# A change to a kernel

A Trainium2 kernel in raw Bass. Each change is traced through the code before it is run; then its result is given, and at the end why.

## The inputs

From the reference program:

~~~python
D_MODEL = 1024
BATCH = 1
SEQ = 256
DEPTH = 1
MOBA_HEAD_DIM = 64
MOBA_HEADS = (D_MODEL // 2) // MOBA_HEAD_DIM
MOBA_WIDTH = MOBA_HEADS * MOBA_HEAD_DIM
MOBA_BLOCK = 256
MOBA_TOPK = 3
Q_BLOCK = 128
GLA_HEADS = 4
GLA_VAL_DIM = (D_MODEL // 2) // GLA_HEADS
GLA_KEY_DIM = GLA_VAL_DIM // 2
GLA_VWIDTH = GLA_HEADS * GLA_VAL_DIM
GLA_KWIDTH = GLA_HEADS * GLA_KEY_DIM
GLA_GATE_RANK = 16
GLA_GATE_TAU = 16.0
GLA_CHUNK = 64
MIX_WIDTH = MOBA_WIDTH + GLA_VWIDTH
IN_COLS = 3 * MOBA_WIDTH + 2 * GLA_KWIDTH + 2 * GLA_VWIDTH + GLA_GATE_RANK
D_FF = 256 * ((8 * D_MODEL // 3 + 255) // 256)
CONV_WIDTH = 3
ROPE_THETA = 10000.0
EPS = 1e-6
CHUNK = 64
D_FF_2 = 2816
FFN_RES_WEIGHT = 0.5
ADA_SUBLAYERS = 3
ADA_WIDTH = ADA_SUBLAYERS * 3 * D_MODEL
MLA_HEADS = 8
MLA_Q_RANK = 256
MLA_KV_RANK = 128
MLA_NOPE = 64
MLA_ROPE = 32
MLA_V = 64
CA_HEADS = 8
CA_HEAD_DIM = 64
CA_LEFT_CHUNKS = 8
CA_BAND = CA_LEFT_CHUNKS + 1
MAX_REL_DIST = 256
CA_WIDTH = CA_HEADS * CA_HEAD_DIM
def setup_inputs(seed=0):
    out = dict(first_inputs(seed))
    for name, value in second_inputs(seed + 1).items():
        if name != "x":
            out[name + "_2"] = value
    return out
def setup_inputs(seed=0):
    import zlib
    import numpy as np
    out = dict(_drawn_inputs(seed))
    spreads = {}
    factors = {'attn_norm_g': 2.708,
     'b_gate': 3.076,
     'gla_norm_g': 6.217,
     'ffn_norm_g': 3.948,
     'conv_b': 3.994,
     'final_norm_g': 2.769,
     'mla_q_norm_2': 8.0,
     'mla_kv_norm_2': 3.218,
     'rel_bias_2': 4.312,
     'ffn2_norm_2': 3.782}
    for name, (base, spread) in spreads.items():
        noise = np.random.default_rng([zlib.crc32(name.encode()), seed]).standard_normal(out[name].shape)
        drawn = base * np.exp(spread * noise) if base else spread * noise
        out[name] = __import__('jax').numpy.asarray(drawn.astype(out[name].dtype))
    for name, factor in factors.items():
        out[name] = (out[name] * factor).astype(out[name].dtype)
    return out
~~~

## The kernel

This version passes the check below. Parts that the changes do not touch are left out, as marked.

~~~python
from contextlib import ExitStack
import numpy as np
import concourse.bass as bass
from concourse import mybir
P = 128
D = 1024
S = 256
KC = D // P
DFF = 2816
FT = DFF // P
HALF = 1024
NSLOT = 4
# ... lines 13 to 18 stand in the diff
C_OUT1 = C_IN1 + 12
C_UP = [C_OUT1 + 4, 0, 0]
C_DN = [C_UP[0] + FT, 0, 0]
C_UP[1] = C_DN[0] + FT // 2
C_DN[1] = C_UP[1] + FT
C_IN2 = C_DN[1] + FT // 2
C_UQ = C_IN2 + 6
C_UV = C_IN2 + 7
C_CAV = C_IN2 + 8
C_GATE = C_IN2 + 10
C_BR = C_IN2 + 18
C_OUT2 = C_BR + 4
C_UP[2] = C_OUT2 + 4
# ... lines 32 to 49 left out
def build(nc, w, ada_w, x_in, cols_in, tab_in, gmask_in, glr_in, gup_in, bias_in, c_in, pos_in, out):
# ... lines 51 to 57 left out
    with ExitStack() as ctx:
        sb = lambda name, shape, dt=F32: ctx.enter_context(nc.sbuf_tensor(name, shape, dt))
        sem = lambda name: ctx.enter_context(nc.semaphore(name))
        raw = sb("raw", [P, NSLOT, HALF])
        w_hi = sb("w_hi", [P, NSLOT, HALF], F32R)
        w_lo = sb("w_lo", [P, NSLOT, HALF], F32R)
        X = sb("X", [P, KC, S])
        xn = sb("xn", [P, KC, S])
        xh = sb("xh", [P, KC, S], F32R)
        xl = sb("xl", [P, KC, S], F32R)
        rstd = sb("rstd", [P, S])
        sd = sb("sd", [P, 2, S])
# ... lines 70 to 74 left out
        mod = sb("mod", [P, 3, 24])
        modA = sb("modA", [P, 3, KC])
# ... lines 77 to 98 left out
        b1 = phase([("qT", [P, 4, S], F32), ("kz", [P, 2, 4, S], F32), ("mv", [P, 2, 512], F32),
                    ("gv", [P, 2, 512], F32), ("gq", [P, 2, S], F32), ("gkz", [P, 2, 2, S], F32),
                    ("gr", [P, 4, S], F32), ("G", [P, 2, S], F32), ("E", [P, 2, 2, S], F32),
                    ("QL", [P, 2, 2, S], F32), ("KL", [P, 2, 2, 2, S], F32), ("AT0", [P, 4, S], F32),
                    ("AT1", [P, 4, P], F32), ("og", [P, 4, S], F32), ("qraw", [P, 2, 2 * S], F32),
                    ("rt", [P, 2, 2 * S], F32), ("glr", [P, S], F32), ("w_glr", [P, 128], F32),
# ... lines 105 to 115 left out
        ps = ctx.enter_context(nc.psum_tensor("ps", [P, 8, 512], F32))
        x_landed = [sem(f"x_landed{i}") for i in range(4)]
# ... lines 118 to 121 left out
        hi_ready, lo_ready, half_used = sem("hi_ready"), sem("lo_ready"), sem("half_used")
        bank_free = [sem("bank0_free"), sem("bank1_free")]
        mean_ready, consts_ready, pool_zero = sem("mean_ready"), sem("consts_ready"), sem("pool_zero")
        resid_done, sq_done, ss_done, sd_done, rstd_done, eps_mixed = map(
            sem, ("resid_done", "sq_done", "ss_done", "sd_done", "rstd_done", "eps_mixed"))
        xt_ready, xh_ready, xl_ready = map(sem, ("xt_ready", "xh_ready", "xl_ready"))
        own_act, own_dve, own_pool = sem("own_act"), sem("own_dve"), sem("own_pool")
        cv_base, cv_gate, cv_own, sg_done, av_done, ah_done, act_ready, down_full = map(
            sem, ("cv_base", "cv_gate", "cv_own", "sg_done", "av_done", "ah_done", "act_ready", "down_full"))
# ... lines 131 to 135 left out
        lv_d, lv_e, lv_q, lv_k, lv_full, lv_copied = map(sem, ("lv_d", "lv_e", "lv_q", "lv_k", "lv_full", "lv_copied"))
        go_full, go_sq, go_ss, go_sd, gr_silu, go_v, yg_hi, yg_ready = map(
            sem, ("go_full", "go_sq", "go_ss", "go_sd", "gr_silu", "go_v", "yg_hi", "yg_ready"))
# ... lines 139 to 142 left out
        pe_rot, pe_done, br_used, br_done, mh_ready, ml_ready, bm_ready = map(
            sem, ("pe_rot", "pe_done", "br_used", "br_done", "mh_ready", "ml_ready", "bm_ready"))
# ... lines 145 to 150 left out
        def over(ap, n):
            return ap.unsqueeze(1).to_broadcast([ap.shape[0], n, ap.shape[1]])
        def slot(h):
# ... lines 154 to 159 stand in the diff
            def mark(self, ins):
                ins.then_inc(self.s, 1)
                self.n += 1
            def wait(self):
                self.eng.wait_ge(self.s, self.n)
        def bank_use(c):
            other = [(d, 4 if d in (C_OUT1, C_OUT2) else FT // 2) for d in DOWN] + [(C_BR, 4)]
            return c - sum(n for d, n in other if c > d) + 4 * (c > C_UQ) + (c > C_UV)
# ... lines 168 to 170 left out
        def _(sp):
            def load(h, k):
                sp.dma_start(raw[:, k, :], w[h, :, :] if isinstance(h, int) else w[ds(h, 1), :, :].rearrange("a p n -> (a p) n")).then_inc(raw_landed[k], 16)
            for p in range(4):
                sp.dma_start(pair(X, p), x_in[:, 2 * p:2 * p + 2, :]).then_inc(x_landed[p], 16)
            for k in range(NSLOT):
                load(k, k)
            with sp.Fori(1, NHALF // NSLOT) as i:
                for k in range(NSLOT):
                    sp.wait_ge(lo_ready, i * NSLOT + (k - NSLOT + 1))
                    load(i * NSLOT + k, k)
            for h in range(NHALF // NSLOT * NSLOT, NHALF):
# ... lines 183 to 189 stand in the diff
        def _(pool):
            own = Own(pool, own_pool)
            for j, n in enumerate((D, 256, 128)):
# ... lines 193 to 196 left out
            own.mark(pool.memset(ident[:, :], 0.0))
            own.wait()
# ... lines 199 to 205 left out
            for l in range(LEVELS + 1):
# ... lines 207 to 211 left out
                for par in range(2):
                    ins = pool.tensor_tensor(b1["KL"][:, l % 2, par, :, :], b1["gkz"][:, par, :, :], b1["E"][:, l % 2, :, :], ALU.mult)
                ins.then_inc(lv_k, 1)
            def load_ada(n, k):
                src = ada_w[n, :, :] if isinstance(n, int) else ada_w[ds(n, 1), :, :].rearrange("a p n -> (a p) n")
                pool.dma_start(ada_raw[:, k, :], src).then_inc(ada_landed[k], 16)
# ... lines 218 to 246 left out
            pool.wait_ge(half_used, 2 * C_IN2)
# ... lines 248 to 252 left out
            for h in range(8):
                ins = pool.tensor_tensor(b2["bm"][:, h, :], b2["bm"][:, h, :], table("chunked", S), ALU.add)
            ins.then_inc(bm_ready, 1)
        @block.tensor
        def _(pe):
            def three(o, lh, ll, rh, rl, start, stop):
                pe.matmul(o, lh, rh, start=start, stop=False, skip_group_check=True)
                pe.matmul(o, lh, rl, start=False, stop=False, skip_group_check=True)
                return pe.matmul(o, ll, rh, start=False, stop=stop, skip_group_check=True)
            def keep_clock(bank, n):
                for _ in range(n):
                    pe.matmul(ps[:, bank, 0:3 * P], mean[:, 0, :], mean[:, :, :].rearrange("p a n -> p (a n)"), start=True, stop=True)
            def chunk(c, i=0, x_wait=None, tokens_out=False, halves=(0, 1), idle=0):
                ah, al = xh, xl
                u = bank_use(c)
                b = u % 2
                if halves[0] == 0 and not (isinstance(i, int) and u + 2 * i < 2):
                    pe.wait_ge(bank_free[b], u // 2 + i)
                keep_clock(b, idle)
                for half in halves:
                    h = 2 * c + half
# ... lines 274 to 282 stand in the diff
                            if tokens_out:
                                a = slice(f * P, f * P + P)
                                wcol = slice(k * 256, k * 256 + 256)
                                o = ps[:, b, f * 256:f * 256 + 256]
                                pe.matmul(o, ah[:, kc, a], w_hi[:, slot(h), wcol], start=first and f == 0, stop=False, skip_group_check=True)
                                pe.matmul(o, al[:, kc, a], w_hi[:, slot(h), wcol], start=False, stop=False, skip_group_check=True)
                                m = pe.matmul(o, ah[:, kc, a], w_lo[:, slot(h), wcol], start=False, stop=last, skip_group_check=True)
                            else:
                                wc = slice(k * 256 + f * P, k * 256 + f * P + P)
# ... lines 292 to 304 stand in the diff
                if g >= 2:
                    pe.wait_ge(at_y, g - 1)
                t4 = g % 4
                for hh in range(2):
                    h = 2 * t4 + hh
                    for (o, qs, n) in ((ps[:, a, hh * P:hh * P + P], 0, P), (ps[:, a + 1, hh * S:hh * S + S], P, S)):
                        m = pe.matmul(o, q[:, t4, qs:qs + P], kz[:, hh, t4, 0:n], start=True, stop=pe_q is None)
                        if pe_q is not None:
                            m = pe.matmul(o, pe_q[:, h // 4, qs:qs + P], pe_k[:, h % 4, 0:n], start=False, stop=True)
# ... lines 314 to 338 left out
            def level(l):
                if l <= LEVELS:
# ... lines 341 to 347 stand in the diff
                    bank = 2 + i
                    before = {0: n - 2, 1: n - 2}[i] if l <= LEVELS else (15 - 1 if i == 0 else 13)
# ... lines 350 to 356 stand in the diff
                chunk(c0 + 1)
                with pe.Fori(0, FT // 2 - 1) as i:
                    for v in range(2):
                        chunk(c0 + 2 + v, i=i)
            def down_half(h, rh, rl, i=0, start=False):
# ... lines 362 to 391 stand in the diff
                down_half(h0, act_hi[:, 0, :], act_lo[:, 0, :], start=True)
                down_half(h0 + 1, act_hi[:, 1, :], act_lo[:, 1, :])
# ... lines 394 to 397 left out
                pe.wait_ge(act_ready, FT * f + FT)
                for k in (18, 19):
# ... lines 400 to 409 stand in the diff
            m.then_inc(glr_done, 1)
            chunk(1)
            pe.wait_ge(glr_sb, 1)
            for ht in range(2):
                m = pe.matmul(ps[:, 3, ht * S:ht * S + S], b1["w_gup"][:, ht * P:ht * P + P], b1["glr"][:, :], start=ht == 0, stop=True, skip_group_check=True)
            m.then_inc(gup_done, 1)
            chunk(2)
            chunk(3)
# ... lines 418 to 437 left out
            for g in range(4):
# ... lines 439 to 445 left out
                else:
                    pe.wait_ge(lv_copied, 17)
# ... lines 448 to 463 left out
                                  start=True, stop=True).then_inc(go_ss, 1)
                att_o(g, b1["pt1"], b1["mv"])
# ... lines 466 to 482 stand in the diff
            for j in range(3):
                m = pe.matmul(ps[:, 2, (j // 2) * S:(j // 2) * S + S], mean[:, 1 + j // 2, :], b2["latsq"][:, j, :],
                              start=j == 0, stop=j >= 1, skip_group_check=True)
            m.then_inc(lat_ss, 1)
            chunk(C_IN2 + 3)
            evacuated(pe, bank_use(C_IN2 + 1))
            pe.matmul(ps[:, 3, 0:S], table("perm32", P), b2["kpr"][:, :], start=True, stop=True).then_inc(pe_rot, 1)
            chunk(C_IN2 + 4)
# ... lines 491 to 494 left out
            for j in range(5):
                u = bank_use(C_UQ) + j
                pe.wait_ge(bank_free[u % 2], u // 2)
                for f in range(2):
                    o = ps[:, u % 2, f * S:f * S + S]
                    if j < 3:
                        wc = slice((2 * j + f) * P, (2 * j + f) * P + P)
                        three(o, w_hi[:, slot(h), wc], w_lo[:, slot(h), wc], b2["cqh"][:, 0, :], b2["cql"][:, 0, :], f == 0, False)
                        m = three(o, w_hi[:, slot(h + 1), wc], w_lo[:, slot(h + 1), wc], b2["cqh"][:, 1, :], b2["cql"][:, 1, :], False, True)
                    else:
                        s_ = slot(h + j - 3)
                        wc = slice(768 + f * P, 768 + f * P + P)
# ... lines 507 to 538 left out
            for c in range(8):
# ... lines 540 to 544 left out
                chunk(C_GATE + c, halves=(1,))
# ... lines 546 to 548 left out
                o2(g)
            for n in range(4):
# ... lines 551 to 557 stand in the diff
                    pe.wait_ge(br_used, 2 * (n - 1))
                for half in range(2):
                    h = 2 * c + half
                    pe.wait_ge(lo_ready, h + 1)
                    for k in range(2):
# ... lines 563 to 569 stand in the diff
                if k % 2 == 0:
                    pe.wait_ge(ml_ready, k // 2 + 1)
# ... lines 572 to 578 stand in the diff
            own = Own(act, own_act)
            f = nc.scalar.activation
# ... lines 581 to 585 left out
            act.dma_start(b1["gmask"][:, :, :], gmask_in).then_inc(gmask_landed, 16)
            def hi(c, i=0, halves=(0, 1)):
                for half in halves:
                    h = 2 * c + half
                    act.wait_ge(raw_landed[slot(h)], (i + (h // NSLOT + 1)) * 16)
                    if not (isinstance(i, int) and h + 4 * i < NSLOT):
# ... lines 592 to 622 stand in the diff
            def bank2(b):
                return ps[:, b, :].rearrange("p (a n) -> p a n", a=2)
# ... lines 625 to 635 left out
            def att_pt(g, pt):
                act.wait_ge(at_t, g + 1)
                f(pt[:, g % 2, 0:512], ps[:, 5 + 2 * (g % 2), :], ACT.Copy).then_inc(at_p0, 1)
            def att_yh(g, yh, k):
                act.wait_ge(at_o, g + 1)
                f(yh[:, k, :], ps[:, 4 + 2 * (g % 2), 256:512], ACT.Copy).then_inc(at_yh, 1)
# ... lines 642 to 644 left out
            def level_e(l):
                act.wait_ge(lv_d, l + 1)
                own.mark(f(b1["E"][:, l % 2, :, :], b1["E"][:, l % 2, :, :], ACT.Abs))
                own.wait()
                f(b1["E"][:, l % 2, :, :], b1["E"][:, l % 2, :, :], ACT.Exp, scale=-1.0 / 16).then_inc(lv_e, 1)
# ... lines 650 to 682 left out
            def ffn_up(fi, c0, ada=None):
                conv = fi == 0
                hi(c0 + 1)
                for j in range(2):
                    up_step(conv, fi, c0 + j, j)
                    if fi == 0 and j == 0:
                        gain_means()
                    if ada is not None:
                        ada_sum(ada, j)
                with act.Fori(0, FT // 2 - 1) as i:
                    for v in range(2):
                        up_step(conv, fi, c0 + 2 + v, 2 + v, i=i)
                        if ada is not None:
                            ada_sum(ada, 2 + v, i * 2)
# ... lines 697 to 756 left out
            for g in range(4):
# ... lines 758 to 765 left out
                if g == 3:
                    for j in range(2):
                        act.wait_ge(go_full, j + 1)
                        f(b1["og"][:, 2 * j:2 * j + 2, :], bank2(2 + j), ACT.Copy)
                        f(b1["g_sd"][:, 2 * j:2 * j + 2, :], bank2(2 + j), ACT.Square).then_inc(go_sq, 1)
                    for j in range(2):
                        act.wait_ge(go_ss, j + 1)
                        f(b1["g_sd"][:, 2 * j:2 * j + 2, :], bank2(2 + j), ACT.Sqrt, bias=epsc[:, 0:1]).then_inc(go_sd, 1)
# ... lines 774 to 783 left out
            for j in range(2):
                act.wait_ge(go_v, j + 1)
                f(b1["yh1"][:, 4 + 2 * j:6 + 2 * j, :], b1["og"][:, 2 * j:2 * j + 2, :], ACT.Copy).then_inc(yg_hi, 1)
# ... lines 787 to 790 left out
            squares(0)
            root(1)
            norm_hi(1)
            act.wait_ge(c_landed, 16)
# ... lines 795 to 808 stand in the diff
            b = full(C_IN2)
            f(b2["lat"][:, 0:2, :], bank2(b), ACT.Copy)
            f(b2["latsq"][:, 0:2, :], bank2(b), ACT.Square).then_inc(bank_free[b], 1)
            hi(C_IN2 + 2)
            b = full(C_IN2 + 1)
            f(b2["lat"][:, 2, :], ps[:, b, 0:S], ACT.Copy)
            f(b2["latsq"][:, 2, :], ps[:, b, 0:S], ACT.Square).then_inc(lat_sq, 1)
            f(b2["kpr"][:, :], ps[:, b, S:2 * S], ACT.Copy).then_inc(bank_free[b], 1)
            hi(C_IN2 + 3)
            b = full(C_IN2 + 2)
            f(b2["caq"][:, 0:2, :], bank2(b), ACT.Copy).then_inc(bank_free[b], 1)
            act.wait_ge(lat_ss, 1)
            f(b2["l_sd"][:, :, :], bank2(2), ACT.Sqrt, bias=epsc[:, 0:1]).then_inc(lat_sd, 1)
            hi(C_IN2 + 4)
            b = full(C_IN2 + 3)
            f(b2["caq"][:, 2:4, :], bank2(b), ACT.Copy).then_inc(bank_free[b], 1)
            act.wait_ge(lat_v, 1)
            f(b2["cqh"][:, :, :], b2["lat"][:, :, :], ACT.Copy).then_inc(lat_hi, 1)
# ... lines 827 to 847 left out
            for j in range(2):
# ... lines 849 to 853 left out
                f(b2["v2"][:, j, :], ps[:, b, :], ACT.Copy).then_inc(bank_free[b], 1)
# ... lines 855 to 859 left out
            for c in range(8):
# ... lines 861 to 868 left out
                f(b2["th"][:, 2 * c:2 * c + 2, :], bank2(b), ACT.Tanh, scale=0.5).then_inc(bank_free[b], 1)
            for c in range(4):
                hi(C_BR + c + 1)
            for p in range(4):
                act.wait_ge(br_done, p + 1)
                f(pair(xh, p), pair(xn, p), ACT.Copy).then_inc(mh_ready, 1)
                if p == 1:
# ... lines 876 to 887 stand in the diff
            own = Own(dve, own_dve)
            v = nc.vector
            def lo(c, i=0, halves=(0, 1)):
                for half in halves:
                    h = 2 * c + half
                    dve.wait_ge(hi_ready, h + 1 + 4 * i)
                    v.tensor_tensor(w_lo[:, slot(h), :], raw[:, slot(h), :], w_hi[:, slot(h), :].bitcast(F32), ALU.subtract).then_inc(lo_ready, 1)
            def rstd_of(n, k=0):
                dve.wait_ge(sd_done, n + 1)
                v.reciprocal(rstd[:, :], sd[:, k, :]).then_inc(rstd_done, 1)
                dve.wait_ge(rstd_done, n + 1)
            def norm_plain(n, m, gain):
# ... lines 900 to 915 stand in the diff
                    for k in (2 * p, 2 * p + 1):
                        ins = v.scalar_tensor_tensor(out=X[:, k, :], in0=X[:, k, :], scalar=col(gain, k), in1=rstd[:, :], op0=ALU.mult, op1=ALU.mult)
                    ins.then_inc(resid_done, 1)
            def norm_mod(n, m, sub, twice=False):
                if twice:
# ... lines 921 to 937 stand in the diff
                    v.scalar_tensor_tensor(out=X[:, k, :], in0=X[:, k, :], scalar=col("fin1_g", k), in1=rstd[:, :], op0=ALU.mult, op1=ALU.mult)
            def full(c):
                dve.wait_ge(half_used, 2 * c + 2)
                return bank_use(c) % 2
            def out_down(n, c0, gate=None, start=1):
                for c in range(start, 4):
                    lo(c0 + c)
# ... lines 945 to 964 stand in the diff
                c1, c2 = 6.28125, 0.0019340515136718750
                c3 = 2 * np.pi - c1 - c2
# ... lines 967 to 969 left out
                own.mark(v.tensor_copy(ang, pos[:, :]))
                own.wait()
                own.mark(v.tensor_scalar(ang, ang, col("freq"), None, ALU.mult))
                own.wait()
                for j, off in enumerate((0.0, 0.25)):
                    own.mark(v.tensor_scalar(kf, ang, float(1 / (2 * np.pi)), off, ALU.mult, ALU.add))
                    own.wait()
                    own.mark(v.tensor_scalar(kf, kf, magic, None, ALU.add))
                    own.wait()
                    own.mark(v.tensor_scalar(kf, kf, magic, None, ALU.subtract))
                    own.wait()
                    r = tr[:, j, :]
                    own.mark(v.scalar_tensor_tensor(out=r, in0=kf, scalar=-c1, in1=ang, op0=ALU.mult, op1=ALU.add))
                    own.wait()
                    own.mark(v.scalar_tensor_tensor(out=r, in0=kf, scalar=-c2, in1=r, op0=ALU.mult, op1=ALU.add))
                    own.wait()
                    own.mark(v.scalar_tensor_tensor(out=r, in0=kf, scalar=-float(c3), in1=r, op0=ALU.mult, op1=ALU.add))
                    own.wait()
                    if j:
                        own.mark(v.tensor_scalar(r, r, float(np.pi / 2), None, ALU.add))
                        own.wait()
                    ins = v.tensor_scalar(r, r, 3.1415925, -3.1415925, ALU.min, ALU.max)
                ins.then_inc(trig_red, 1)
            def rope(c):
# ... lines 994 to 999 left out
                two = lambda ap: ap.rearrange("p (a n) -> p a n", a=2)
# ... lines 1001 to 1006 left out
                else:
                    dve.wait_ge(pool_zero, 3)
                    for par in range(2):
                        a = slice(64 * par, 64 * par + 64)
                        ins = v.tensor_tensor(b1["kz"][a, par, 2 * (c - 4):2 * (c - 3), :], two(rt[a, 0, :]), two(rt[a, 1, :]), ALU.add)
                    ins.then_inc(rope_done, 1)
            def att_mask(g, sm, st, scale, mask):
# ... lines 1014 to 1023 left out
                own.wait()
                v.tensor_reduce(s[:, 0:2], s0, AX.X, ALU.max, negate=True)
                v.tensor_reduce(s[:, 2:4], s1, AX.X, ALU.max, negate=True).then_inc(at_m, 1)
            def att_norm(g, sm, st):
# ... lines 1028 to 1030 left out
                own.wait()
# ... lines 1032 to 1038 left out
            def att_y(g, yh, yl, k):
                dve.wait_ge(at_yh, g + 1)
                v.tensor_tensor(yl[:, k, :], ps[:, 4 + 2 * (g % 2), 256:512], yh[:, k, :].bitcast(F32), ALU.subtract).then_inc(at_y, 1)
            causal = lambda a, b: over(table("causal", S)[:, a:b], 2)
            chunked = lambda a, b: over(table("chunked", S)[:, a:b], 2)
            def level_d(l):
                if l >= 2:
                    dve.wait_ge(lv_k, l - 1)
                    dve.wait_ge(lv_q, l - 1)
                p = 1 << l
                G = b1["G"][:, :, :].rearrange("p a (m q) -> p (a m) q", q=2 * p)
                E = b1["E"][:, l % 2, :, :].rearrange("p a (m q) -> p (a m) q", q=2 * p)
                ref = G[:, :, p - 1:p].to_broadcast([P, 2 * S // (2 * p), 2 * p])
                v.tensor_tensor(E, G, ref, ALU.subtract).then_inc(lv_d, 1)
            def level_q(l):
# ... lines 1054 to 1060 stand in the diff
                    dve.wait_ge(gmask_landed, 16)
                for i in range(1 if l == LEVELS else 2):
                    n = 2 * l + i if l <= LEVELS else 2 * LEVELS + 1 + i
# ... lines 1064 to 1075 stand in the diff
                vv = j % 2
                n = FT * fi + j + 1 + 2 * i
                if conv:
                    dve.wait_ge(cv_base, n)
                    src = lambda t2, k: ps[:, b, t2 * S:t2 * S + S - k]
                    tap = lambda t2, k: cols[:, ds(i * 2 + (COL["conv_w"] + 44 * (2 - k) + j + FT * t2), 1)]
                    y = lambda t2, k: cv[:, vv, t2, k:S]
                    for t2 in range(2):
                        v.scalar_tensor_tensor(out=y(t2, 1), in0=src(t2, 1), scalar=tap(t2, 1), in1=y(t2, 1), op0=ALU.mult, op1=ALU.add).then_inc(cv_own, 1)
                    for t2 in range(2):
                        dve.wait_ge(cv_own, 3 * (j + 1) + 6 * i - 2 + t2)
                        ins = v.scalar_tensor_tensor(out=y(t2, 2), in0=src(t2, 2), scalar=tap(t2, 2), in1=y(t2, 2), op0=ALU.mult, op1=ALU.add)
# ... lines 1088 to 1091 left out
                    v.tensor_tensor(av[:, vv, :], sg[:, vv, :], cv[:, vv, 1, :], ALU.mult).then_inc(cv_own, 1)
                    lo(c + 2, i=i, halves=(1,))
                    dve.wait_ge(cv_own, 3 * (j + 1) + 6 * i)
                else:
# ... lines 1096 to 1098 left out
                    v.tensor_tensor(av[:, vv, :], sg[:, vv, :], ps[:, b, S:2 * S], ALU.mult).then_inc(bank_free[b], 1)
# ... lines 1100 to 1106 left out
            def ffn_up(fi, c0, residual=None):
                conv = fi == 0
                lo(c0 + 1)
                for j in range(2):
                    up_step(conv, fi, c0 + j, j)
                    if j == 0 and residual:
                        residual()
                with dve.Fori(0, FT // 2 - 1) as i:
                    for vv in range(2):
                        up_step(conv, fi, c0 + 2 + vv, 2 + vv, i=i)
# ... lines 1117 to 1147 left out
            own.mark(v.scalar_tensor_tensor(out=b1["E"][:, 0, :, :], in0=b1["QL"][:, 0, :, :], scalar=0.0, in1=b1["KL"][:, 0, 1, :, :],
                                            op0=ALU.min, op1=ALU.subtract))
# ... lines 1150 to 1205 left out
            for j in range(2):
# ... lines 1207 to 1214 left out
                for h in (2 * j, 2 * j + 1):
                    ins = v.scalar_tensor_tensor(out=b1["og"][:, h, :], in0=b1["og"][:, h, :], scalar=col("gla_g", h), in1=b1["g_sd"][:, h, :],
# ... lines 1217 to 1237 left out
            for j in range(3):
                ins = v.scalar_tensor_tensor(out=lat[:, j, :], in0=lat[:, j, :], scalar=col("q_g", j) if j < 2 else col("kv_g"),
# ... lines 1240 to 1250 left out
            for j in range(4):
                a = slice(32 * j, 32 * j + 32)
                ins = v.tensor_tensor(b2["kpz"][a, j, :], b2["rt2"][a, 0:S], b2["rt2"][a, S:2 * S], ALU.add)
# ... lines 1254 to 1261 left out
            two = lambda ap: ap.rearrange("p (a n) -> p a n", a=2)
# ... lines 1263 to 1265 left out
            v.tensor_tensor(b2["qpe"][:, :, :], two(b2["qpr"][:, :]), two(b2["rt2"][:, :]), ALU.add).then_inc(pe_done, 1)
# ... lines 1267 to 1287 left out
            def merge_lo(p):
                dve.wait_ge(mh_ready, p + 1)
                v.tensor_tensor(pair(xl, p), pair(xn, p), pair(xh, p).bitcast(F32), ALU.subtract).then_inc(ml_ready, 1)
            for n in range(4):
                c, br, cc = C_BR + n, n // 2, n % 2
                lo(c + 1)
                dve.wait_ge(half_used, 2 * c + 2)
                for f2 in range(2):
# ... lines 1296 to 1302 stand in the diff
                if n == 2:
                    merge_lo(0)
# ... lines 1305 to 1307 left out
            out_down(3, C_OUT2, gate=1)
            norm_mod(5, 4, 2)
            ffn_up(2, C_UP[2])
# ... lines 1311 to 1386 left out
def kernel(**inputs):
# ... lines 1388 to 1390 left out
    tab, gmask = _constants()
# ... lines 1392 to 1408 left out
~~~

## The check

Each version is built for the chip and then run in the instruction-level simulator with its race detector on. The run must end, and the outputs must be finite and agree with the reference within bounds. A version can fail by a data race, a semaphore race, a deadlock, NaN or inf, wrong values, a read of memory that it has not written, or a refusal by the build. The simulator fills memory that was never written with NaN and refuses most reads of bytes that still belong to an earlier tile.

## Change 1, to the kernel above

~~~diff
--- before.py
+++ after.py
@@ -13,6 +13,8 @@
 EPS = 1e-6
 NEG = -1e30
 IDLE = 6
+DONE = [(0, 2), (2, 2), (4, 2), (6, 1), (7, 1)]
+NEXT = [(0, 1), (1, 1), (2, 2), (4, 2), (6, 2)]
 LEVELS = 7
 NADA = 72
 C_IN1 = 0
@@ -154,6 +156,16 @@
             return h % NSLOT
         def pair(a, p):
             return a[:, 2 * p:2 * p + 2, :]
+        def tiles(a, k):
+            return a[:, k[0]:k[0] + k[1], :]
+        def later(a, l):
+            if l >= LEVELS:
+                return a
+            if len(a.shape) == 2:
+                return a.rearrange("p (m two q) -> p m two q", two=2, q=1 << l)[:, :, 1, :]
+            return a.rearrange("p h (m two q) -> p h m two q", two=2, q=1 << l)[:, :, :, 1, :]
+        def down_out(ft):
+            return ps[:, 4 + ft // 2, (ft % 2) * S:(ft % 2) * S + S] if ft < KC - 1 else ps[:, 3, 0:S]
         class Own:
             def __init__(self, eng, s):
                 self.eng, self.s, self.n = eng, s, 0
@@ -183,7 +195,7 @@
                 sp.wait_ge(lo_ready, h - NSLOT + 1)
                 load(h, slot(h))
             for p in range(4):
-                sp.wait_ge(resid_done, 21 + p)
+                sp.wait_ge(resid_done, 5 * len(DONE) + 1 + p)
                 sp.dma_start(out[:, 2 * p:2 * p + 2, :], pair(X, p)).then_inc(out_written, 16)
             sp.wait_ge(out_written, 64)
         @block.gpsimd
@@ -274,9 +286,8 @@
                     pe.wait_ge(lo_ready, h + 1 + 4 * i)
                     for k in range(4):
                         kc = 4 * half + k
-                        if x_wait is not None and kc % 2 == 0:
-                            s, n = x_wait
-                            pe.wait_ge(s, n + kc // 2 + 1)
+                        if x_wait is not None and kc in [k0 for k0, _ in NEXT]:
+                            pe.wait_ge(xl_ready, x_wait + 1 + [k0 for k0, _ in NEXT].index(kc))
                         for f in range(2):
                             first = half == 0 and k == 0
                             last = half == 1 and k == 3
@@ -292,13 +303,13 @@
                                 m = three(ps[:, b, f * 256:f * 256 + 256], w_hi[:, slot(h), wc], w_lo[:, slot(h), wc],
                                           ah[:, kc, :], al[:, kc, :], first and f == 0, last)
                     m.then_inc(half_used, 1)
-            def norm_pair(n, p, bank=2, gain=False):
+            def norm_part(n, j, bank=2, gain=False):
                 if not gain:
-                    pe.wait_ge(sq_done, 4 * (n - (n > 2)) + p + 1)
-                for k in (2 * p, 2 * p + 1):
+                    pe.wait_ge(sq_done, len(DONE) * (n - (n > 2)) + j + 1)
+                for k in range(DONE[j][0], sum(DONE[j])):
                     m = pe.matmul(ps[:, bank, 0:S], gmean[:, k, :] if gain else mean[:, 0, :], xn[:, k, :],
                                   start=k == 0, stop=k == KC - 1, skip_group_check=True)
-                if p == 3:
+                if j == len(DONE) - 1:
                     m.then_inc(ss_done, 1)
             def att_s(g, q, kz, pe_q=None, pe_k=None):
                 a = 4 + 2 * (g % 2)
@@ -341,7 +352,8 @@
                     pe.wait_ge(lv_q, l + 1)
                     pe.wait_ge(lv_k, l + 1)
                 K = (lambda par, ht, a: b1["KL"][:, l % 2, par, ht, a]) if l <= LEVELS else (lambda par, ht, a: b1["gkz"][:, par, ht, a])
-                Q = (lambda ht, a: b1["QL"][:, l % 2, ht, a]) if l <= LEVELS else (lambda ht, a: b1["gq"][:, ht, a])
+                Q = (lambda ht, a: later(b1["QL"][:, l % 2, ht, a], l)) if l <= LEVELS else (lambda ht, a: b1["gq"][:, ht, a])
+                w = P // 2 if l < LEVELS else P
                 lo_, hi_ = slice(0, P), slice(P, S)
                 for i, (ks, qs) in enumerate([(lo_, hi_)] if l == LEVELS else [(lo_, lo_), (hi_, hi_)]):
                     n = (2 * l + i if l < LEVELS else 2 * LEVELS + (0 if l == LEVELS else 1 + i))
@@ -350,7 +362,7 @@
                     if before >= 0:
                         pe.wait_ge(lv_copied, before + 1)
                     for h in range(4):
-                        m = pe.matmul(ps[:, bank, h * P:h * P + P], K(h % 2, h // 2, ks), Q(h // 2, qs), start=True, stop=True)
+                        m = pe.matmul(ps[:, bank, h * w:h * w + w], K(h % 2, h // 2, ks), Q(h // 2, qs), start=True, stop=True)
                     m.then_inc(lv_full, 1)
             def ffn_up(f, c0, x_wait):
                 chunk(c0, x_wait=x_wait, idle=IDLE)
@@ -362,30 +374,30 @@
                 pe.wait_ge(lo_ready, h + 1 + 4 * i)
                 for ft in range(KC):
                     wc = slice(ft * P, ft * P + P)
-                    m = three(ps[:, 4 + ft // 2, (ft % 2) * S:(ft % 2) * S + S], w_hi[:, slot(h), wc], w_lo[:, slot(h), wc],
-                              rh, rl, start and ft % 2 == 0, False)
+                    m = three(down_out(ft), w_hi[:, slot(h), wc], w_lo[:, slot(h), wc],
+                              rh, rl, start and (ft % 2 == 0 or ft == KC - 1), False)
                 m.then_inc(half_used, 1)
             def down_last(h, ah, al, k0, n):
-                def norm_part(p):
-                    norm_pair(n, p)
+                def part(j):
+                    norm_part(n, j)
                     if n == 2:
-                        norm_pair(3, p, bank=3, gain=True)
+                        norm_part(3, j, bank=1, gain=True)
                 if n == 2:
                     pe.wait_ge(gmean_ready, 1)
                 pe.wait_ge(lo_ready, h + 2)
                 for ft in range(KC):
                     wc = slice(ft * P, ft * P + P)
                     for k in range(2):
-                        m = three(ps[:, 4 + ft // 2, (ft % 2) * S:(ft % 2) * S + S], w_hi[:, slot(h + k), wc], w_lo[:, slot(h + k), wc],
+                        m = three(down_out(ft), w_hi[:, slot(h + k), wc], w_lo[:, slot(h + k), wc],
                                   ah[:, k0 + k, :], al[:, k0 + k, :], False, k == 1)
-                    if ft in (1, 3, 5):
+                    if ft in (1, 3, 5, 6):
                         m.then_inc(down_full, 1)
                     if ft == KC - 1:
                         m.then_inc(half_used, 2)
                     if ft in (5, 6):
-                        norm_part(ft - 5)
-                norm_part(2)
-                norm_part(3)
+                        part(ft - 5)
+                for j in (2, 3, 4):
+                    part(j)
             def ffn_down(f, c0, n):
                 h0 = 2 * c0
                 pe.wait_ge(act_ready, FT * f + FT - 4)
@@ -400,10 +412,10 @@
                     down_half(h0 + k, act_hi[:, k, :], act_lo[:, k, :])
                 down_last(h0 + 20, act_hi, act_lo, 20, n)
             pe.wait_ge(mean_ready, 1)
-            keep_clock(0, 2 * IDLE)
-            for p in range(4):
-                norm_pair(0, p)
-            chunk(0, x_wait=(xl_ready, 0), idle=IDLE)
+            keep_clock(0, IDLE)
+            for j in range(len(DONE)):
+                norm_part(0, j)
+            chunk(0, x_wait=0, idle=IDLE)
             pe.wait_ge(aux_landed, 32)
             for kc in range(KC):
                 m = pe.matmul(ps[0:16, 3, 0:S], b1["w_glr"][:, kc * 16:kc * 16 + 16], xn[:, kc, :], start=kc == 0, stop=kc == KC - 1)
@@ -466,17 +478,18 @@
                 if g == 2:
                     level(8)
             pe.wait_ge(at_y, 4)
+            pe.wait_ge(go_sd, 2)
             for k in range(6):
                 if k == 4:
                     pe.wait_ge(yg_ready, 1)
                 down_half(2 * C_OUT1 + k, b1["yh1"][:, k, :], b1["yl1"][:, k, :], start=k == 0)
             pe.wait_ge(yg_ready, 2)
             down_last(2 * C_OUT1 + 6, b1["yh1"], b1["yl1"], 6, 1)
-            ffn_up(0, C_UP[0], (xl_ready, 4))
+            ffn_up(0, C_UP[0], 1 * len(NEXT))
             ffn_down(0, C_DN[0], 2)
-            ffn_up(1, C_UP[1], (xl_ready, 8))
+            ffn_up(1, C_UP[1], 2 * len(NEXT))
             ffn_down(1, C_DN[1], 4)
-            chunk(C_IN2, x_wait=(xl_ready, 12), idle=IDLE)
+            chunk(C_IN2, x_wait=3 * len(NEXT), idle=IDLE)
             chunk(C_IN2 + 1)
             chunk(C_IN2 + 2)
             pe.wait_ge(lat_sq, 1)
@@ -551,7 +564,7 @@
                 br, c = n // 2, C_BR + n
                 if n % 2 == 0:
                     pe.wait_ge(at_y, 8 + 4 * br)
-                if n == 0:
+                if n == 1:
                     evacuated(pe, bank_use(C_GATE + 6))
                     evacuated(pe, bank_use(C_GATE + 7))
                 if n >= 2:
@@ -563,7 +576,7 @@
                         for f in range(4):
                             wc = slice(k * 512 + f * P, k * 512 + f * P + P)
                             kk = 4 * br + 2 * half + k
-                            m = three(ps[:, 2 * (n % 2) + f // 2, (f % 2) * S:(f % 2) * S + S], w_hi[:, slot(h), wc], w_lo[:, slot(h), wc],
+                            m = three(ps[:, 2 * ((n + 1) % 2) + f // 2, (f % 2) * S:(f % 2) * S + S], w_hi[:, slot(h), wc], w_lo[:, slot(h), wc],
                                       b2["yh2"][:, kk, :], b2["yl2"][:, kk, :], half == 0 and k == 0 and f % 2 == 0, half == 1 and k == 1)
                     m.then_inc(half_used, 1)
             for k in range(6):
@@ -572,7 +585,7 @@
                 down_half(2 * C_OUT2 + k, xh[:, k, :], xl[:, k, :], start=k == 0)
             pe.wait_ge(ml_ready, 4)
             down_last(2 * C_OUT2 + 6, xh, xl, 6, 5)
-            ffn_up(2, C_UP[2], (xl_ready, 16))
+            ffn_up(2, C_UP[2], 4 * len(NEXT))
             ffn_down(2, C_DN[2], 6)
         @block.scalar
         def _(act):
@@ -592,31 +605,31 @@
                         act.wait_ge(half_used, h - NSLOT + 1 + 4 * i)
                     f(w_hi[:, slot(h), :], raw[:, slot(h), :], ACT.Copy).then_inc(hi_ready, 1)
             def squares(resid):
-                for p in range(4):
+                for j, k in enumerate(DONE):
                     if resid is None:
-                        act.wait_ge(x_landed[p], 16)
+                        act.wait_ge(x_landed[k[0] // 2], 16)
                     else:
-                        act.wait_ge(resid_done, resid + p + 1)
-                    f(pair(xn, p), pair(X, p), ACT.Square).then_inc(sq_done, 1)
+                        act.wait_ge(resid_done, resid * len(DONE) + j + 1)
+                    f(tiles(xn, k), tiles(X, k), ACT.Square).then_inc(sq_done, 1)
                 act.wait_ge(consts_ready, 1)
                 f(epsc[:, 2:3], epsc[:, 0:1], ACT.Sqrt)
             def root(n):
                 act.wait_ge(ss_done, n + 1)
                 f(sd[:, 0, :], ps[:, 2, 0:S], ACT.Sqrt, bias=epsc[:, 0:1]).then_inc(sd_done, 1)
             def norm_hi(m):
-                for p in range(4):
-                    act.wait_ge(xt_ready, 4 * m + p + 1)
-                    f(pair(xh, p), pair(xn, p), ACT.Copy).then_inc(xh_ready, 1)
+                for j, k in enumerate(NEXT):
+                    act.wait_ge(xt_ready, len(NEXT) * m + j + 1)
+                    f(tiles(xh, k), tiles(xn, k), ACT.Copy).then_inc(xh_ready, 1)
             def norm_mod_hi(m, sub):
                 act.wait_ge(mod_ready, 1 if sub == 0 else 2)
-                for p in range(4):
-                    act.wait_ge(xt_ready, 4 * m + p + 1)
-                    if p:
-                        for k in (2 * p, 2 * p + 1):
-                            ins = f(xn[:, k, :], xn[:, k, :], ACT.Identity, scale=modA[:, sub, k:k + 1], bias=mod[:, sub, k:k + 1])
+                for j, k in enumerate(NEXT):
+                    act.wait_ge(xt_ready, len(NEXT) * m + j + 1)
+                    if j > 1:
+                        for kk in range(k[0], sum(k)):
+                            ins = f(xn[:, kk, :], xn[:, kk, :], ACT.Identity, scale=modA[:, sub, kk:kk + 1], bias=mod[:, sub, kk:kk + 1])
                         own.mark(ins)
                         own.wait()
-                    f(pair(xh, p), pair(xn, p), ACT.Copy).then_inc(xh_ready, 1)
+                    f(tiles(xh, k), tiles(xn, k), ACT.Copy).then_inc(xh_ready, 1)
             def full(c):
                 act.wait_ge(half_used, 2 * c + 2)
                 return bank_use(c) % 2
@@ -795,14 +808,14 @@
             f(cact[:, :], cact[:, :], ACT.Silu).then_inc(cact_ready, 1)
             ffn_up(0, C_UP[0], ada=0)
             ffn_down(C_DN[0], ada=0)
-            squares(4)
+            squares(1)
             act.wait_ge(eps_mixed, 1)
             f(sd[:, 1, :], sd[:, 1, :], ACT.Sqrt, bias=epsc[:, 1:2]).then_inc(sd_done, 1)
             root(2)
             norm_mod_hi(2, 0)
             ffn_up(1, C_UP[1], ada=NADA // 2)
             ffn_down(C_DN[1], ada=NADA // 2)
-            squares(8)
+            squares(2)
             root(4)
             norm_mod_hi(3, 1)
             hi(C_IN2 + 1)
@@ -876,12 +889,12 @@
                     hi(C_OUT2 + 1)
             for c in range(1, 4):
                 hi(C_OUT2 + c + 1)
-            squares(12)
+            squares(3)
             root(5)
             norm_mod_hi(4, 2)
             ffn_up(2, C_UP[2])
             ffn_down(C_DN[2], last=True)
-            squares(16)
+            squares(4)
             root(6)
         @block.vector
         def _(dve):
@@ -900,16 +913,17 @@
                 rstd_of(n)
                 if n == 0:
                     dve.wait_ge(cols_landed, 16)
-                for p in range(4):
-                    for k in (2 * p, 2 * p + 1):
+                for j, (k0, n_) in enumerate(NEXT):
+                    for k in range(k0, k0 + n_):
                         ins = v.scalar_tensor_tensor(out=xn[:, k, :], in0=X[:, k, :], scalar=col(gain, k), in1=rstd[:, :], op0=ALU.mult, op1=ALU.mult)
                     ins.then_inc(xt_ready, 1)
-                    if p:
-                        norm_lo(m, p - 1)
-                norm_lo(m, 3)
-            def norm_lo(m, p):
-                dve.wait_ge(xh_ready, 4 * m + p + 1)
-                v.tensor_tensor(pair(xl, p), pair(xn, p), pair(xh, p).bitcast(F32), ALU.subtract).then_inc(xl_ready, 1)
+                    if j:
+                        norm_lo(m, j - 1)
+                norm_lo(m, len(NEXT) - 1)
+            def norm_lo(m, j):
+                dve.wait_ge(xh_ready, len(NEXT) * m + j + 1)
+                k = NEXT[j]
+                v.tensor_tensor(tiles(xl, k), tiles(xn, k), tiles(xh, k).bitcast(F32), ALU.subtract).then_inc(xl_ready, 1)
             def norm_in_place(n, gain):
                 rstd_of(n)
                 for p in range(4):
@@ -921,17 +935,17 @@
                     dve.wait_ge(ss_done, n + 2)
                     own.mark(v.tensor_scalar(sd[:, 1, :], ps[:, 2, 0:S], EPS, None, ALU.mult))
                     own.wait()
-                    v.tensor_tensor(sd[:, 1, :], ps[:, 3, 0:S], sd[:, 1, :], ALU.add).then_inc(eps_mixed, 1)
+                    v.tensor_tensor(sd[:, 1, :], ps[:, 1, 0:S], sd[:, 1, :], ALU.add).then_inc(eps_mixed, 1)
                 rstd_of(n, 1 if twice else 0)
-                own.mark(v.tensor_tensor(pair(xn, 0), pair(X, 0), over(rstd[:, :], 2), ALU.mult))
-                own.wait()
                 for k in range(2):
-                    ins = v.tensor_scalar(xn[:, k, :], xn[:, k, :], modA[:, sub, k:k + 1], mod[:, sub, k:k + 1], ALU.mult, ALU.add)
-                ins.then_inc(xt_ready, 1)
-                for p in range(1, 4):
-                    v.tensor_tensor(pair(xn, p), pair(X, p), over(rstd[:, :], 2), ALU.mult).then_inc(xt_ready, 1)
-                    norm_lo(m, p - 1)
-                norm_lo(m, 3)
+                    own.mark(v.tensor_tensor(xn[:, k, :], X[:, k, :], rstd[:, :], ALU.mult))
+                    own.wait()
+                    v.tensor_scalar(xn[:, k, :], xn[:, k, :], modA[:, sub, k:k + 1], mod[:, sub, k:k + 1], ALU.mult, ALU.add).then_inc(xt_ready, 1)
+                norm_lo(m, 0)
+                for j in range(2, len(NEXT)):
+                    v.tensor_tensor(tiles(xn, NEXT[j]), tiles(X, NEXT[j]), over(rstd[:, :], 2), ALU.mult).then_inc(xt_ready, 1)
+                    norm_lo(m, j - 1)
+                norm_lo(m, len(NEXT) - 1)
             def fin1_residual():
                 rstd_of(3)
                 for k in range(KC):
@@ -945,20 +959,21 @@
                 lo(c0 + 4)
                 add_down(n, c0 + 4, gate)
             def add_down(n, c_end, gate):
-                for p in range(4):
-                    if p < 3:
-                        dve.wait_ge(down_full, 3 * n + p + 1)
+                for j, (k0, n_) in enumerate(DONE):
+                    if j < len(DONE) - 1:
+                        dve.wait_ge(down_full, (len(DONE) - 1) * n + j + 1)
                     else:
                         dve.wait_ge(half_used, 2 * c_end)
-                    ins = add_pair(4 + p, p) if gate is None else gated_pair(4 + p, p, gate)
+                    for k in range(k0, k0 + n_):
+                        src = down_out(k)
+                        if gate is not None:
+                            ins = v.scalar_tensor_tensor(out=X[:, k, :], in0=src, scalar=mod[:, gate, 16 + k:17 + k], in1=X[:, k, :],
+                                                         op0=ALU.mult, op1=ALU.add)
+                        elif n_ == 1:
+                            ins = v.tensor_tensor(X[:, k, :], src, X[:, k, :], ALU.add)
+                    if gate is None and n_ == 2:
+                        ins = v.tensor_tensor(tiles(X, (k0, 2)), ps[:, 4 + k0 // 2, :].rearrange("p (a n) -> p a n", a=2), tiles(X, (k0, 2)), ALU.add)
                     ins.then_inc(resid_done, 1)
-            def add_pair(b, p):
-                return v.tensor_tensor(pair(X, p), ps[:, b, :].rearrange("p (a n) -> p a n", a=2), pair(X, p), ALU.add)
-            def gated_pair(b, p, gate):
-                for k in (2 * p, 2 * p + 1):
-                    ins = v.scalar_tensor_tensor(out=X[:, k, :], in0=ps[:, b, (k % 2) * S:(k % 2) * S + S], scalar=mod[:, gate, 16 + k:17 + k],
-                                                 in1=X[:, k, :], op0=ALU.mult, op1=ALU.add)
-                return ins
             def rope_trig():
                 tr, pos = b1["trig"], b1["posi"]
                 magic = 12582912.0
@@ -1054,7 +1069,8 @@
                 dve.wait_ge(lv_e, l + 1)
                 if l >= 2:
                     dve.wait_ge(lv_full, 2 * (l - 1))
-                v.tensor_tensor(b1["QL"][:, l % 2, :, :], b1["gq"][:, :, :], b1["E"][:, l % 2, :, :], ALU.mult).then_inc(lv_q, 1)
+                v.tensor_tensor(later(b1["QL"][:, l % 2, :, :], l), later(b1["gq"][:, :, :], l), later(b1["E"][:, l % 2, :, :], l),
+                                ALU.mult).then_inc(lv_q, 1)
             def level_copy(l):
                 if l == 0:
                     dve.wait_ge(pool_zero, 5)
@@ -1064,12 +1080,17 @@
                     dve.wait_ge(lv_full, n + 1)
                     if n >= 2:
                         dve.wait_ge(lv_copied, n - 1)
-                    src = ps[:, 2 + i, :].rearrange("p (h n) -> p h n", h=4)
+                    w = P // 2 if l < LEVELS else P
+                    src = ps[:, 2 + i, 0:4 * w].rearrange("p (h n) -> p h n", h=4)
                     if l == LEVELS:
                         v.tensor_copy(b1["AT0"][:, :, P:S], src).then_inc(lv_copied, 1)
                     else:
                         dst = b1["AT0"][:, :, 0:P] if i == 0 else b1["AT1"][:, :, :]
-                        v.copy_predicated(dst, over(b1["gmask"][:, l if l < LEVELS else LEVELS, :], 4), src).then_inc(lv_copied, 1)
+                        mask = over(b1["gmask"][:, min(l, LEVELS), :], 4)
+                        if l < LEVELS:
+                            dst, mask = later(dst, l), later(mask, l)
+                            src = src.rearrange("p h (m q) -> p h m q", q=1 << l)
+                        v.copy_predicated(dst, mask, src).then_inc(lv_copied, 1)
             def up_step(conv, fi, c, j, i=0):
                 u = bank_use(c)
                 b = u % 2
@@ -1296,7 +1317,7 @@
                     k = 4 * cc + 2 * f2
                     th = b2["th"][:, 8 * br + k:8 * br + k + 2, :]
                     dst = xn[:, k:k + 2, :] if br == 0 else b2["caz"][:, cc, 2 * f2:2 * f2 + 2, :]
-                    v.scalar_tensor_tensor(out=dst, in0=th, scalar=1.0, in1=two(ps[:, 2 * cc + f2, :]), op0=ALU.add, op1=ALU.mult).then_inc(br_used, 1)
+                    v.scalar_tensor_tensor(out=dst, in0=th, scalar=1.0, in1=two(ps[:, 2 * (1 - cc) + f2, :]), op0=ALU.add, op1=ALU.mult).then_inc(br_used, 1)
                     if br == 1:
                         dve.wait_ge(br_used, 2 * n + f2 + 1)
                         v.tensor_tensor(xn[:, k:k + 2, :], xn[:, k:k + 2, :], dst, ALU.add).then_inc(br_done, 1)
~~~

### Trace

1. Hunks, in order.
- Constants: `DONE` splits 8 tiles as 2,2,2,1,1; `NEXT` as 1,1,2,2,2.
- `tiles`, `later`, `down_out`: views; `down_out(7)` moves from bank 7 to bank 3, columns 0:256.
- SP: final `resid_done` threshold.
- `chunk`: `x_wait` is now an integer base on `xl_ready`.
- `norm_part`: five parts per norm, `sq_done`, bank 2, bank 1 for the gain norm.
- `level`: Q narrowed to 64 columns below level 7, banks 2 and 3.
- `down_half`/`down_last`: `down_out`, four `down_full` increments, five parts.
- PE start: fewer idle matmuls, five parts.
- Before the first output projection: new `pe.wait_ge(go_sd, 2)`; new `xl_ready` bases.
- Branch projection: bank pairs swapped, `evacuated` moved to n == 1.
- ACT: `squares`, `norm_hi`, `norm_mod_hi` counts.
- DVE: `norm_plain`, `norm_lo`, `norm_mod`, `add_down`, `level_q`, `level_copy`, branch reads.

2. Residual counts. `add_down` increments `resid_done` once per entry of `DONE`, 5 per call. The old final wait of 21 followed five calls of 4; the new one is 25 + 1 + p, and `norm_in_place` still increments four times. `squares(0..4)` waits 1..5, 6..10, 11..15, 16..20, 21..25. These agree.

3. `sq_done`. Norm 0 waits 1..5, norm 1 6..10, norm 2 11..15. Norm 4 has n - 1 = 3, so 16..20; norms 5 and 6 give 21..25 and 26..30. ACT makes 5 per `squares`, six times, 30 in all. On first load `x_landed[k[0] // 2]` is 0,1,2,3,3, which covers tiles 6 and 7.

4. `down_full`. Increments at ft 1,3,5,6, four per call; the wait is `4*n + j + 1` for j 0..3. The last part waits `half_used` at `2 * c_end`, raised at ft 7. Is there a cycle? `part(0)` runs after ft 5 and needs the first `add_down` part, whose increment came at ft 1. `part(1)` runs before ft 7 and needs the increment of ft 3. Parts 2 and 3 need ft 5 and 6, part 4 needs `half_used`, and all three follow ft 7. The next chunk's `hi` needs `half_used` at most `2*c_end - 2`, present before `down_last`. No cycle.

5. `xt_ready`, `xh_ready`, `xl_ready`: 5 per norm. `norm_mod` makes two increments for k = 0 and 1, then three for j = 2..4; `norm_lo` is called for 0, 1, 2, 3, 4. ACT applies the affine only for j > 1, matching the two tiles DVE finishes itself. `chunk` waits at kc 0,1,2,4,6 for base + 1..5; kc 3, 5 and 7 sit in pairs already waited. Bases 0, 5, 10, 15, 20 match m = 0..4. DVE waits for k = 0 before its `norm_lo` through ACT's `xh_ready`, so the in-place affine is finished.

6. Bank 3 as output tile 7. First projection: banks 2 and 3 hold the GLA output and its mean, read by ACT's Sqrt, which increments `go_sd`. `pe.wait_ge(go_sd, 2)` puts the first `down_half`'s write to bank 3 after those reads. Does it hang? The `go_ss` matmuls precede it on PE, and ACT's two Sqrts stand in the g == 3 iteration. Some ACT lines before them are left out, so a `hi` there is not visible; halves 24 to 27 of that projection need only `half_used` up to 24, which the first twelve chunks supply. `level_copy` reads ended with `lv_copied` 17.

7. Does the start flag suit bank 3? `start and (ft % 2 == 0 or ft == KC - 1)` makes tile 7's first matmul a `first_mm`. The Trainium skill's PSUM page says it clears the bits of that bank only, so banks 6 and 7 keep their groups. Tile 6 is even and starts bank 7. DVE reads bank 7 after `down_full` while PE writes bank 3, different banks; the norm matmuls use bank 2.

8. Gain norm in bank 1. Last use before it: FFN 0 step 21 has `bank_use` 12 + 21 = 33, bank 1. `down_last` follows the wait `act_ready` 22, and the activations need the conv taps that read that bank; the tap increments themselves are left out, but `av` consumes `cv[:, vv, 1, :]`, which those reads produce. Next use: `keep_clock(b, idle)` in FFN 1 comes before any `xl_ready` wait. Is b equal to 1 there? `C_UP[1]` = 49, minus 4 and 11 gives 34, so bank 0. `chunk(c0 + 1)` takes bank 1 only after chunk `c0` waited `xl_ready` 11..15, which follow `eps_mixed` and `rstd_of`. Closed. DVE waits `ss_done` 4, which follows the last gain matmul.

9. Branch banks. n = 0..3 now write 2/3, 0/1, 2/3, 0/1; DVE reads `2 * (1 - cc) + f2`: 2/3, 0/1, 2/3, 0/1. They match. Gate chunks occupy 0 and 1, so `evacuated` at n == 1 is in time. n = 2 waits `br_used` 2 and n = 3 waits 4, the previous users of each pair. Then `down_half` writes bank 3 after `ml_ready` 1: DVE issues `merge_lo(0)` after waiting `br_used` 6, its own bank 3 read of n = 2, f2 = 1. Closed. Idle matmuls of FFN 2: `C_UP[2]` = 108, minus 34, plus 5, is 79, bank 1, last read at n = 3, long before the norm parts PE has waited for.

10. Narrow levels. `level_d` takes its reference at `p - 1` of each 2p block, so a query of level l lies in the second half, index `two` = 1, and its key in the first. `later` keeps exactly those queries: for l = 0, columns 1,3,...,127; for l = 3, columns 8..15, 24..31 and so on; for l = 6, columns 64..127. Each gives 64. The mask table's construction is left out; this decomposition, with |G - ref| for both factors, is only meaningful on that half. Level 7 and 8 keep full width: w is P, and for level 7 `later` returns its argument.

11. Are the skipped QL halves read? PE reads `later(...)` of the same level and slot, exactly the written columns: splitting 256 and then slicing 128 leaves parity unchanged because 2q divides 128. Level 7 writes all of QL slot 1. PSUM reads cover `0:4 * w`, precisely what four matmuls at `h * w` write. Untouched AT entries remain as the zero fill awaited through `pool_zero` 5.

12. Shapes. `level_q` operands are [P,2,m,q], `copy_predicated` operands [P,4,m,q], equal on all sides: partition plus three free dims, within the 4-D layout the SBUF page gives. The mask is a stride-0 head dim split in its last dim. PE's moving operand is [P,m,q] of 64 elements against a flat [P,64] output: could the builder refuse? Counts agree and the hardware walks patterns; the Trainium skill does not state a shape-equality rule, so a small doubt remains. Only one PSUM input is used per DVE instruction.

13. Weighing. Counts, bank handovers and column selection all close. The riskiest access is tile 7 in bank 3 at the first projection, closed by PE's waits before it, on `at_y` and `go_sd`; next is the gain norm in bank 1, closed by the even `bank_use(C_UP[1])`. Residual risk is the builder's treatment of the three-dim moving operand and unseen lines. The forecast is a pass.

Verdict before the run: it passes the check (chance of passing: 84 in 100).

### Result

The version passed the check.

## Why change 1 passed

A near version failed with a data race:

~~~text
PsumBankConflict: PSUM bank conflict (core 0): DVE READ(ps) and the earlier PE WRITE(ps) both use PSUM bank 7, partitions 0-31, and nothing orders them: the earlier instruction is PE instruction #940 and engine DVE is only synchronized with PE instructions through #932.
Prior Instruction I-1374 :  PE Matmult out=[dt.float32@ps_set+3840:[[4096, 128], [1, 256]]] in=[dt.float32r@yh1_set+1792:[[2048, 128], [1, 256]], dt.float32r@w_lo_set+3968:[[4096, 128], [1, 128]]] start_tensor_calc=False stop_tensor_calc=True tile_size=(128, 128) tile_position=(0, 0)  update:S[half_used]+=2
[cut]
~~~

From that version to this one:

~~~diff
--- before.py
+++ after.py
@@ -165,4 +165,6 @@
                 return a.rearrange("p (m two q) -> p m two q", two=2, q=1 << l)[:, :, 1, :]
             return a.rearrange("p h (m two q) -> p h m two q", two=2, q=1 << l)[:, :, :, 1, :]
+        def down_out(ft):
+            return ps[:, 4 + ft // 2, (ft % 2) * S:(ft % 2) * S + S] if ft < KC - 1 else ps[:, 3, 0:S]
         class Own:
             def __init__(self, eng, s):
@@ -373,6 +375,6 @@
                 for ft in range(KC):
                     wc = slice(ft * P, ft * P + P)
-                    m = three(ps[:, 4 + ft // 2, (ft % 2) * S:(ft % 2) * S + S], w_hi[:, slot(h), wc], w_lo[:, slot(h), wc],
-                              rh, rl, start and ft % 2 == 0, False)
+                    m = three(down_out(ft), w_hi[:, slot(h), wc], w_lo[:, slot(h), wc],
+                              rh, rl, start and (ft % 2 == 0 or ft == KC - 1), False)
                 m.then_inc(half_used, 1)
             def down_last(h, ah, al, k0, n):
@@ -380,5 +382,5 @@
                     norm_part(n, j)
                     if n == 2:
-                        norm_part(3, j, bank=3, gain=True)
+                        norm_part(3, j, bank=1, gain=True)
                 if n == 2:
                     pe.wait_ge(gmean_ready, 1)
@@ -387,5 +389,5 @@
                     wc = slice(ft * P, ft * P + P)
                     for k in range(2):
-                        m = three(ps[:, 4 + ft // 2, (ft % 2) * S:(ft % 2) * S + S], w_hi[:, slot(h + k), wc], w_lo[:, slot(h + k), wc],
+                        m = three(down_out(ft), w_hi[:, slot(h + k), wc], w_lo[:, slot(h + k), wc],
                                   ah[:, k0 + k, :], al[:, k0 + k, :], False, k == 1)
                     if ft in (1, 3, 5, 6):
@@ -477,4 +479,5 @@
                     level(8)
             pe.wait_ge(at_y, 4)
+            pe.wait_ge(go_sd, 2)
             for k in range(6):
                 if k == 4:
@@ -933,5 +936,5 @@
                     own.mark(v.tensor_scalar(sd[:, 1, :], ps[:, 2, 0:S], EPS, None, ALU.mult))
                     own.wait()
-                    v.tensor_tensor(sd[:, 1, :], ps[:, 3, 0:S], sd[:, 1, :], ALU.add).then_inc(eps_mixed, 1)
+                    v.tensor_tensor(sd[:, 1, :], ps[:, 1, 0:S], sd[:, 1, :], ALU.add).then_inc(eps_mixed, 1)
                 rstd_of(n, 1 if twice else 0)
                 for k in range(2):
@@ -963,5 +966,5 @@
                         dve.wait_ge(half_used, 2 * c_end)
                     for k in range(k0, k0 + n_):
-                        src = ps[:, 4 + k // 2, (k % 2) * S:(k % 2) * S + S]
+                        src = down_out(k)
                         if gate is not None:
                             ins = v.scalar_tensor_tensor(out=X[:, k, :], in0=src, scalar=mod[:, gate, 16 + k:17 + k], in1=X[:, k, :],
~~~

The fragile place is the split of the last tile pair in `DONE` into `(6, 1)` and `(7, 1)`. `add_down` reads tile 6 once the `down_full` raised at `ft` 6 arrives, while PE goes on to tile 7.

In the near version tile 7 sat at bank 4 + 7 // 2 = 7, tile 6's bank. The message names PE #940, a write at 3840 = 7 * 512 + 256, with `half_used` += 2: tile 7's last matmul. DVE was ordered only through #932. The gap of eight equals the two norm matmuls of `part(1)` plus six for tile 7.

The passing line is `if ft < KC - 1 else ps[:, 3, 0:S]` in `down_out`, used by both writers and by `add_down`. The rule is in the message and in the Trainium skill's PSUM page: two engines may not touch one bank and quadrant unordered, even at disjoint columns.

Bank 3 had to be free. The gain norm moved to bank 1, `start and (ft % 2 == 0 or ft == KC - 1)` opens the new group, and PE's waits on `at_y` 4 and `go_sd` 2 hold it until ACT has read the GLA means. Before the change, the pair was read after `half_used` reached `2 * c_end`, when PE had finished bank 7.

On a chip. No chip run of this version is shown, and a pass in the simulator leaves that open.

The trace in hindsight. The forecast was right. Step 7 decided it: "DVE reads bank 7 after `down_full` while PE writes bank 3, different banks", which is the pair that the near version's message names, and step 6 closed the bank's earlier use. The counts of 25 + 1 + p, 30 squares, `bank_use` 33, 34 and 79, and half 27 needing 24 all hold. Step 10 rested on the left-out mask table, step 6 on left-out ACT lines, and step 8 on left-out tap increments. Step 12 left open whether the builder takes a split moving operand against a flat output; the pass settles that for the builder and the simulator.

To carry over. When a drain of PSUM is split so that one engine reads a tile while PE still writes the next, check that the two tiles lie in different banks, and that the newly used bank's last readers are waited for.
